# A change to a kernel

A Trainium2 kernel in Tile. Each change is traced through the code before it is run; then its result is given, and at the end why.

## The inputs

From the reference program:

~~~python
D_MODEL = 1024
BATCH = 1
SEQ = 512
DEPTH = 2
N_BRANCH = 4
MIX_W = D_MODEL // N_BRANCH
HEAD_DIM = 64
BLOCK = 128
A_HEADS = MIX_W // HEAD_DIM
A_KV = A_HEADS // 2
WINDOW = 128
B_HEADS = MIX_W // HEAD_DIM
B_KV = B_HEADS // 2
ROPE_THETA = 10000.0
GRID_W = 64
C_VDIM = HEAD_DIM
C_DIM = C_VDIM // 2
C_HEADS = MIX_W // C_VDIM
C_KV = C_HEADS // 2
D_HEADS = 4
D_KDIM = MIX_W // D_HEADS
D_VDIM = MIX_W // D_HEADS
CHUNK = 64
N_META = 16
FRONT = (-N_META) % BLOCK
META_END = FRONT + N_META
N_BUCKETS = 32
MAX_DIST = 128
D_FF = -(-(8 * D_MODEL) // (3 * 256)) * 256
RMS_EPS = 1e-6
MASK_VALUE = -1e30
F_FLOOR = 1e-30
IN_TOTAL = sum(IN_WIDTHS)
DEPTH_2 = 1
CTX_LEN = 256
N_FOURIER_GROUPS = 4
FOURIER_GROUP_DIM = 128
FOURIER_WIDTH = N_FOURIER_GROUPS * FOURIER_GROUP_DIM
DN_HEADS = 8
DN_HEAD_DIM = 128
DN_WIDTH = DN_HEADS * DN_HEAD_DIM
DN_CONV = 3
DN_CHUNK = 64
N_DIR = 2
N_BRANCH_2 = 2
D_FF_2 = 2816
FFN_CONV = 3
NORM_EPS = 1e-6
L2_EPS = 1e-6
OFF_F = 0
def setup_inputs(seed=0):
    out = dict(first_inputs(seed))
    for name, value in second_inputs(seed + 1).items():
        if name != "x":
            out[name + "_2"] = value
    return out
def setup_inputs(seed=0):
    import zlib
    import numpy as np
    out = dict(_drawn_inputs(seed))
    spreads = {}
    factors = {'attn_sink': 8.0,
     'qk_norm_q': 8.0,
     'qk_norm_k': 8.0,
     'ctx_2': 5.516,
     'c_ctx_2': 7.737,
     'b_ada_2': 3.713,
     'norm_pre_mix_2': 7.302,
     'norm_post_mix_2': 21.947,
     'norm_pre_ffn_2': 18.856,
     'norm_post_ffn_2': 33.124,
     'dn_norm_2': 8.0}
    for name, (base, spread) in spreads.items():
        noise = np.random.default_rng([zlib.crc32(name.encode()), seed]).standard_normal(out[name].shape)
        drawn = base * np.exp(spread * noise) if base else spread * noise
        out[name] = __import__('jax').numpy.asarray(drawn.astype(out[name].dtype))
    for name, factor in factors.items():
        out[name] = (out[name] * factor).astype(out[name].dtype)
    return out
~~~

## The kernel

This version passes the check below. Parts that the changes do not touch are left out, as marked.

~~~python
import math
from contextlib import ExitStack
import numpy as np
import concourse.bass as bass
import concourse.tile as tile
from concourse import mybir
from concourse._compat import with_exitstack
from concourse.masks import make_identity
F32 = mybir.dt.float32
F32R = mybir.dt.float32r
I32 = mybir.dt.int32
AF = mybir.ActivationFunctionType
# ... lines 13 to 16 left out
P = 128
D = 1024
KT = D // P
NM = 16
S = 512
T = NM + S
DEPTH = 2
TILES = [(0, NM)] + [(NM + P * i, NM + P * (i + 1)) for i in range(4)]
HALVES = [(0, T // 2), (T // 2, T)]
# ... lines 26 to 31 stand in the diff
DFF = 2816
DN = 128
# ... lines 34 to 38 left out
def shape_constants():
# ... lines 40 to 43 left out
    bucket = (n[:, None] >= steps[None, :]).sum(1) + np.where(rel > 0, 16, 0)
# ... lines 45 to 48 left out
    col = np.concatenate([np.arange(NM), np.tile(np.arange(64), 8)]).astype(np.float32)
    inv = (np.float32(10000.0) ** (-np.arange(0, 32, 2, dtype=np.float32) / np.float32(32))).astype(np.float32)
    ar, ac = row[:, None] * inv[None, :], col[:, None] * inv[None, :]
# ... lines 52 to 88 left out
class Builder:
    def __init__(self, ctx, tc, ins, consts, out, dbg=None, stop=None):
        self.ctx, self.tc, self.nc = ctx, tc, tc.nc
        self.I, self.C, self.out, self.dbg, self.stop = ins, consts, out, dbg or {}, stop
# ... lines 93 to 95 left out
        self.wst = e(tc.tile_pool(name="wst", bufs=3))
        self.wsp = e(tc.tile_pool(name="wsp", bufs=3))
        self.sm = e(tc.tile_pool(name="small", bufs=4))
        self.ps = e(tc.tile_pool(name="ps", bufs=2, space=PSUM))
        self.dr = e(tc.tile_pool(name="dr", bufs=1, space=DRAM))
    def nm(self, s):
        self.n += 1
        return f"{s}_{self.n}"
    def psum(self, tag):
        bufs = {"g": 2, "s": 2, "t": 3, "y": 1}[tag]
        return self.ps.tile([P, 512], F32, tag=tag, bufs=bufs, name=self.nm("ps" + tag))
    def small(self, w, tag="sm", dtype=F32):
        return self.sm.tile([P, w], dtype, tag=f"{tag}{w}", name=self.nm("sm"))
    def dump(self, name, ap, c0=0):
        if name in self.dbg:
            k = ap.shape[1]
            self.nc.sync.dma_start(self.dbg[name].rearrange("p (k n) -> p k n", k=k), ap[:, :, c0:])
# ... lines 113 to 116 left out
    def wload(self, src, kt, ncol, pairs=False):
        st = self.wst.tile([P, 1024], F32, tag="wst", name=self.nm("wst"))
        st = st[:, : kt * ncol].rearrange("p (k n) -> p k n", n=ncol)
        o = 0
        for s in src if isinstance(src, list) else [src]:
            n = s.shape[1]
            if pairs:
                s = s.rearrange("(u k c) n -> u c k n", u=2, k=2)
                for u in range(2):
                    self.nc.sync.dma_start(st[64 * u : 64 * u + 64, :, o : o + n], s[u])
            else:
                self.nc.sync.dma_start(st[:, :, o : o + n], s.rearrange("(k p) n -> p k n", p=P))
            o += n
        hi = self.wsp.tile([P, 1024], F32R, tag="wh", name=self.nm("wh"))
        lo = self.wsp.tile([P, 1024], F32R, tag="wl", name=self.nm("wl"))
        hi = hi[:, : kt * ncol].rearrange("p (k n) -> p k n", n=ncol)
        lo = lo[:, : kt * ncol].rearrange("p (k n) -> p k n", n=ncol)
        self.split(hi, lo, st)
        return hi, lo
# ... lines 136 to 152 left out
    def prep(self):
        nc, I, C = self.nc, self.I, self.C
# ... lines 155 to 183 left out
        with self.tc.tile_pool(name="prep", bufs=4, side="right") as pp:
# ... lines 185 to 195 left out
    def col(self, name, k):
        o = self.off[name] + k
        return self.vec[:, o : o + 1]
    def prep1(self):
        nc, I, C = self.nc, self.I, self.C
# ... lines 201 to 218 left out
    def shear(self, h, y0, y1, n=P):
        t = self.sh[h]
        return bass.AP(t.tensor, t.offset + 640 + y0, [[VW - 1, n], [P * VW, 4], [1, y1 - y0]])
    def load_h(self):
        nc, I, C = self.nc, self.I, self.C
        self.new_h()
        self.hdram = [self.dr.tile([P, KT, T], F32, name=f"hd{l}") for l in range(DEPTH)]
        with self.tc.tile_pool(name="loadh", bufs=1, side="right") as pp:
# ... lines 227 to 255 left out
    def norm_stats(self, h, c0, c1, pool, rb=None):
# ... lines 257 to 275 left out
        nc.vector.tensor_scalar(v[:, cs], v[:, cs], -0.5, 1.5, ALU.mult, ALU.add)
        nc.vector.tensor_mul(rb[:, cs], rb[:, cs], v[:, cs])
        return rb
    def gained(self, h, gname, l, cols):
        nc = self.nc
        c0, c1 = cols
        xh = self.xp.tile([P, KT, T], F32R, tag="xh", name=self.nm("xh"))
        xl = self.xp.tile([P, KT, T], F32R, tag="xl", name=self.nm("xl"))
        for k in range(KT):
            g = self.col(gname, l * KT + k)
            nc.scalar.activation(xh[:, k, c0:c1], h[:, k, c0:c1], AF.Copy, scale=g)
            nc.vector.scalar_tensor_tensor(
                xl[:, k, c0:c1], h[:, k, c0:c1], g, xh[:, k, c0:c1].bitcast(F32), ALU.mult, ALU.subtract
# ... lines 289 to 292 left out
    def fm(self, W, mc, X, chunks, evac, kt=KT, tag="g", rows=P):
        (wh, wl), (xh, xl) = W, X
        for a, b in chunks:
            ps = self.psum(tag)
            self.gemm(
                ps[:rows, : b - a], kt, lambda k: (wh[:, k, mc], wl[:, k, mc]), lambda k: (xh[:, k, a:b], xl[:, k, a:b])
            )
            with self.tc.high_priority(offset=AHEAD):
                evac(ps[:, : b - a], a, b)
    def tblock(self, W, X, rb, pool, meta=True):
        nc = self.nc
        raw = pool.tile([P, T], F32, tag="qkf", bufs=RB, name=self.nm("tbl"))
        self.fm(W, slice(0, P), X, HALVES, lambda ps, a, b: nc.vector.tensor_mul(raw[:, a:b], ps, rb[:, a:b]))
        ps = self.psum("t").rearrange("p (i n) -> p i n", n=P)
# ... lines 307 to 313 left out
    def tmaj(self, ps, Ws, X, a, b, kt=KT):
        xh, xl = X
        o = 0
        for wh, wl in Ws:
            w = wh.shape[2]
            self.gemm(ps[: b - a, o : o + w], kt, lambda k: (xh[:, k, a:b], xl[:, k, a:b]), lambda k: (wh[:, k], wl[:, k]))
            o += w
# ... lines 321 to 326 stand in the diff
        qt = list(enumerate(TILES))[l:]
        qch = HALVES if l == 0 else MAIN
        c0, c1 = qch[0][0], T
# ... lines 330 to 335 stand in the diff
            with self.tc.tile_pool(name=f"norm{l}", bufs=2) as np_:
                rb = self.norm_stats(self.h, 0, T, np_, self.mp.tile([P, T], F32, name="rb"))
                X = self.gained(self.h, "ln_mix", l, (0, T))
# ... lines 339 to 341 left out
            self.yp = pool(es, "y")
            self.merged = pool(es, "merged").tile([P, KT, T], F32, name="merged")
# ... lines 344 to 381 stand in the diff
            for k in range(KT):
                m = self.merged[:, k, c0:c1]
                nc.scalar.activation(mh[:, k, c0:c1], m, AF.Copy, scale=0.5)
                nc.vector.scalar_tensor_tensor(
                    ml[:, k, c0:c1], m, 0.5, mh[:, k, c0:c1].bitcast(F32), ALU.mult, ALU.subtract
# ... lines 387 to 389 left out
            for k in range(KT):
                W = self.wload(I["w_out"][l][:, P * k : P * k + P], KT, P)
                def evac(ps, a, b):
                    nc.vector.tensor_add(self.h[:, k, a:b], self.h[:, k, a:b], ps)
                self.fm(W, slice(0, P), (mh, ml), qch, evac)
        self.dump(f"hm{l}", self.h, c0)
        if self.stop == f"mix{l}":
            return
        self.ffn1(l, qch)
        self.dump(f"h{l + 1}", self.h, c0)
    def new_h(self):
        self.hes = ExitStack()
# ... lines 402 to 408 stand in the diff
    def gate(self, n, k, w, X, rb, qch, g, pool=False):
        nc = self.nc
        o = 2816 + D * n + P * k
        W = self.wload(w[:, o : o + P], KT, P)
        def ev(ps, a, b):
            if pool:
                nc.scalar.copy(g[:, a:b], ps)
                nc.gpsimd.tensor_mul(g[:, a:b], g[:, a:b], rb[:, a:b])
            else:
                nc.vector.tensor_mul(g[:, a:b], ps, rb[:, a:b])
# ... lines 419 to 450 stand in the diff
        self.scanmask = hp.tile([P, T], F32, name="scanmask")
        nc.gpsimd.dma_start(self.scanmask, self.C["scanmask"])
        go = hp.tile([P, 64], F32, name="go")
        self.bcast(go, I["hgrn_out_norm"][l], 64)
        QD = [hp.tile([P, 2, T], F32, name=self.nm("qd")) for _ in range(2)]
        SP = [hp.tile([P, T], F32, name=self.nm("sp")) for _ in range(4)]
        SN = [hp.tile([P, T], F32, name=self.nm("sn")) for _ in range(4)]
        V = hp.tile([P, 5, 256], F32, name="vd")
        G = hp.tile([P, 5, 256], F32, name="gd")
        for i in range(2):
            W = self.wload(w[:, 1536 + P * i : 1664 + P * i], KT, P)
            def ev_q(ps, a, b):
                for h in range(2):
                    r = slice(64 * h, 64 * h + 64)
                    for d in range(2):
                        nc.vector.scalar_tensor_tensor(
                            QD[i][64 * d : 64 * d + 64, h, a:b], ps[r], 0.125, rb[r, a:b], ALU.mult, ALU.mult
                        )
            self.fm(W, slice(0, P), X, HALVES, ev_q)
            for h in (2 * i, 2 * i + 1):
                cols = [w[:, 1792 + 256 * f + 64 * h : 1856 + 256 * f + 64 * h] for f in range(2)]
                W = self.wload(cols, KT, P)
                def ev_z(ps, a, b):
                    z = hp.tile([P, T // 2], F32, tag="z", bufs=2, name=self.nm("z"))
                    nc.vector.tensor_mul(z, ps, rb[:, a:b])
                    nc.scalar.activation(SP[h][:, a:b], z, AF.Sigmoid)
                    nc.scalar.activation(SN[h][:, a:b], z, AF.Sigmoid, scale=-1.0)
                self.fm(W, slice(0, P), X, HALVES, ev_z)
                if l:
                    c, c1 = self.lb[:, h : h + 1], self.lb1[:, h : h + 1]
                    nc.vector.tensor_scalar(SP[h], SP[h], c1, c, ALU.mult, ALU.add)
                    nc.vector.tensor_scalar_mul(SN[h], SN[h], c1)
        for c in range(2):
            cs = slice(P * c, P * c + P)
            ps, ps0 = self.tblock(self.wload(w[:, 2304 + P * c : 2432 + P * c], KT, P), X, rb, hp)
            nc.scalar.copy(V[:, 1:, cs], ps)
            nc.scalar.copy(V[:NM, 0, cs], ps0)
        for c in range(2):
            cs = slice(P * c, P * c + P)
            ps, ps0 = self.tblock(self.wload(w[:, 2560 + P * c : 2688 + P * c], KT, P), X, rb, hp, l == 0)
            for n, i0, k, src in ((P, 1, 4, ps), (NM, 0, 1, ps0))[: 2 - l]:
# ... lines 492 to 495 left out
                v4 = lambda x: x.rearrange("p k (h e) -> p k h e", e=64)
# ... lines 497 to 508 stand in the diff
            o = O[:n, :, 64 * i0 : 64 * (i0 + k)].rearrange("p h (c e) -> p h c e", e=64)
# ... lines 510 to 512 left out
            v, r = (self.small(8, "dv")[:n, : 2 * k] for _ in range(2))
            nc.vector.tensor_reduce(v.rearrange("p (h c) -> p h c", h=2), sq, AX.X, ALU.add)
            nc.vector.tensor_scalar(v, v, 1.0 / 64, EPS, ALU.mult, ALU.add)
            self.rsqrt(r, v, 2 * k)
            nc.vector.tensor_mul(o, o, r.rearrange("p (h c) -> p h c", h=2).unsqueeze(3).to_broadcast([n, 2, k, 64]))
            g = G[:n, i0 : i0 + k, P * p : P * p + P].rearrange("p c (h e) -> p h c e", h=2)
# ... lines 519 to 525 left out
    def hgrn_head(self, l, h, Q2, f, kk, V, hp):
        nc = self.nc
        c0 = 0 if l == 0 else NM
        q = Q2[:, h % 2]
        def tile_(tag, bufs=1, shape=(P, T)):
            return hp.tile(list(shape), F32, tag=tag, bufs=bufs, name=self.nm(tag))
        F_, B_ = slice(0, 64), slice(64, P)
        f1, f2 = tile_("qs", 2), tile_("ks", 2)
# ... lines 534 to 539 left out
        nc.vector.tensor_tensor_scan(b[F_], self.scanmask[F_], f1[F_], 0.0, ALU.mult, ALU.add)
        nc.vector.tensor_tensor_scan(b[B_, ::-1], self.scanmask[B_, ::-1], f1[B_, ::-1], 0.0, ALU.mult, ALU.add)
        acc = tile_("acc", 2, (P, 4, P))
        acc0 = tile_("acc0", 2, (NM, NM))
        def chunk_mm(kt, qt, meta):
            ps = self.psum("s").rearrange("p (c n) -> p c n", c=4)
            for c in range(4):
                s = slice(NM + P * c, NM + P * c + P)
                nc.tensor.matmul(ps[:, c], kt[:, s], qt[:, s], start=True, stop=True)
            ps0 = None
            if meta:
                ps0 = self.psum("s")
                nc.tensor.matmul(ps0[:NM, :NM], kt[:, :NM], qt[:, :NM], start=True, stop=True)
            return ps, ps0
        ps, ps0 = chunk_mm(kk, q, l == 0)
# ... lines 555 to 557 left out
        for lev in range(7):
            m = 1 << lev
            a0 = c0 if m <= 8 else NM
# ... lines 561 to 566 left out
            ev = e[:, a0:T]
            nc.scalar.activation(ev, ev, AF.Abs)
            nc.scalar.activation(ev, ev, AF.Exp, scale=-1.0)
            qs, ks = tile_("qs", 2), tile_("ks", 2)
            nc.gpsimd.memset(qs, 0.0)
            nc.gpsimd.memset(ks, 0.0)
            for rows, hq, hk in ((F_, 1, 0), (B_, 0, 1)):
                ee = vw(e, rows)
                nc.vector.tensor_mul(vw(qs, rows)[:, :, hq], vw(q, rows)[:, :, hq], ee[:, :, hq])
                nc.gpsimd.tensor_mul(vw(ks, rows)[:, :, hk], vw(kk, rows)[:, :, hk], ee[:, :, hk])
            ps, ps0 = chunk_mm(ks, qs, a0 == 0)
# ... lines 578 to 583 stand in the diff
        nc.vector.tensor_sub(k5[B_], b5[B_], b5[B_, :, 0:1].to_broadcast([64, 4, P]))
        nc.vector.tensor_sub(kd[F_, :NM], b[F_, :NM], b[F_, NM - 1 : NM].to_broadcast([64, NM]))
# ... lines 586 to 594 left out
        nc.vector.tensor_mul(b[:, c0:], b[:, c0:], q[:, c0:])
        kt = tile_("kt", 1, (P, 5, P))
        ps = self.psum("t").rearrange("p (c n) -> p c n", c=4)
        for c in range(4):
            nc.tensor.transpose(ps[:, c], k5[:, c], self.ident)
        nc.scalar.copy(kt[:, 1:5], ps)
        ps = self.psum("t")
        nc.tensor.transpose(ps[:NM, :P], kd[:, :NM], self.ident)
        nc.scalar.copy(kt[:NM, 0], ps[:NM, :P])
        st = tile_("st", 2, (P, 5, 64))
        hs = slice(64 * h, 64 * h + 64)
        ps = self.psum("t").rearrange("p (c n) -> p c n", n=64)
        for c in range(5):
            n = NM if c == 0 else P
            nc.tensor.matmul(ps[:, c], kt[:n, c], V[:n, c, hs], start=True, stop=True)
        nc.vector.memset(st[F_, 0], 0.0)
        nc.vector.memset(st[B_, 4], 0.0)
        for c in range(4):
            nc.vector.scalar_tensor_tensor(
                st[F_, c + 1], st[F_, c], dec[F_, c : c + 1], ps[F_, c], ALU.mult, ALU.add
            )
        for c in range(4, 0, -1):
            nc.vector.scalar_tensor_tensor(
                st[B_, c - 1], st[B_, c], dec[B_, c : c + 1], ps[B_, c], ALU.mult, ALU.add
            )
        ps = self.psum("y").rearrange("p (c n) -> p c n", n=64)
        for c in range(5):
# ... lines 622 to 627 left out
            nc.tensor.matmul(ps[:n, c], at, V[:n, c, hs], start=True, stop=False)
# ... lines 629 to 636 left out
    def scores(self, ps, QK, h, a, b, c, d):
        (qh, ql), r = QK, slice(64 * (h // 2), 64 * (h // 2) + 64)
        for i, (x, k) in enumerate(((ql, qh), (qh, ql), (qh, qh))):
            self.nc.tensor.matmul(ps, x[r, h % 2, a:b], k[r, 2, c:d], start=(i == 0), stop=(i == 2))
    def new_qk(self, pool):
        return tuple(pool.tile([P, 3, T], F32R, tag=t, name=self.nm(t)) for t in ("qkh", "qkl"))
    def new_v(self, pool):
        return tuple(pool.tile([P, 5, P], F32R, tag=t, name=self.nm(t)) for t in ("vh", "vl"))
    def put_v(self, V, W, X, rb, tp):
        ps, ps0 = self.tblock(W, X, rb, tp)
        self.split(V[0][:, 1:], V[1][:, 1:], ps)
        self.split(V[0][:NM, 0], V[1][:NM, 0], ps0)
    def pv(self, i, ktiles, V, hp):
# ... lines 650 to 657 left out
        def head(h, p):
# ... lines 659 to 662 left out
            for k, (_, o) in enumerate(rest):
# ... lines 664 to 669 left out
            if j:
                mm = [(v[:, t], x[:, k, :, :n]) for k, (t, _) in enumerate(rest) for v, x in ((V[0], tl), (V[1], th), (V[0], th))]
                mh, ml = (hp.tile([NM, 2, P], F32R, tag=t, bufs=1, name=self.nm(t)) for t in ("pmh", "pml"))
                self.split(mh[:, :, :n], ml[:, :, :n], pm[:NM, h - 1 : h + 1, :n])
                mm += [(v[:NM, 0], x[:, :, :n]) for v, x in ((V[0], ml), (V[1], mh), (V[0], mh))]
# ... lines 675 to 683 stand in the diff
                for g in range(2):
                    r = slice(64 * g, 64 * g + 64)
                    nc.vector.scalar_tensor_tensor(
# ... lines 687 to 700 stand in the diff
        a2 = pool.tile([P, 4, 400], F32, name="biasA2")
        band = pool.tile([P, 384], F32, name="band")
        nc.sync.dma_start(band, self.C["band"])
# ... lines 704 to 709 left out
        if l == 0:
            a0 = pool.tile([NM, 4, 144], F32, name="biasA0")
# ... lines 712 to 724 stand in the diff
                0: ([(0, 144)], bA[0]),
                1: ([(0, 272)], bA[1]),
                2: ([(0, 400)], bA[2]),
                3: ([(0, 16), (144, 528)], bA[2]),
                4: ([(0, 16), (272, 528)], bA[2]),
            }[i]
            nk = sum(d - c for c, d in keys)
            first = {0: 1, 1: 1, 2: 1, 3: 2, 4: 3}[i]
            kt = [(0, 0)] + [(first + j, NM + P * j) for j in range((nk - NM) // P)]
            head, end = self.pv(i, kt, V, hp)
            for h in range(4):
                ps = self.psum("s")
                o = 0
                for c, d in keys:
                    self.scores(ps[:n, o : o + d - c], QK, h, a, b, c, d)
                    o += d - c
                p = hp.tile([P, 400], F32, tag="pa", bufs=5, name=self.nm("pa"))
                m, s, z = (self.small(1, "nm")[:n] for _ in range(3))
                nc.vector.tensor_tensor_reduce(
                    p[:n, :nk], ps[:n, :nk], bias[:n, h, :nk], 1.0, sink[:n, h : h + 1], ALU.add, ALU.max, m
                )
                nc.vector.tensor_scalar_mul(m, m, -1.0)
                nc.scalar.activation(z, sink[:n, h : h + 1], AF.Exp, bias=m)
                nc.scalar.activation(p[:n, :nk], p[:n, :nk], AF.Exp, bias=m, accum_out=s)
                nc.vector.tensor_add(z, z, s)
# ... lines 750 to 760 stand in the diff
        self.bcast(gq[:, 0], I["qk_norm_q"][l], 64)
        self.bcast(gq[:, 1], I["qk_norm_k"][l], 64)
        nc.vector.tensor_scalar_mul(gq[:, 0], gq[:, 0], 0.125)
        xs = tp.tile([P, 3, 5, 2, 64], F32, name=self.nm("bx"))
        for j in range(3):
            ps, ps0 = self.tblock(self.wload(w[:, 512 + P * j : 640 + P * j], KT, P), X, rb, tp)
            for n, i0, k, src in ((P, 1, 4, ps), (NM, 0, 1, ps0)):
                ti = slice(i0, i0 + k)
                t = tp.tile([P, 4, 2, 64], F32, tag="bt", bufs=3, name=self.nm("bt"))[:n, :k]
                x = tp.tile([P, 4, 2, 64], F32, tag="bt", bufs=3, name=self.nm("bt"))[:n, :k]
                src = (src if i0 else src.unsqueeze(1)).rearrange("p k (h c) -> p k h c", c=64)
                nc.scalar.activation(t, src, AF.Square)
                v, f = (self.small(8, "bv")[:n, : 2 * k] for _ in range(2))
                v2, f2 = (u.rearrange("p (k h) -> p k h", h=2) for u in (v, f))
                nc.vector.tensor_reduce(v2, t, AX.X, ALU.add)
                nc.vector.tensor_scalar(v, v, 1.0 / 64, EPS, ALU.mult, ALU.add)
                self.rsqrt(f, v, 2 * k)
                nc.vector.tensor_mul(x, src, f2.unsqueeze(3).to_broadcast([n, k, 2, 64]))
                nc.vector.tensor_mul(x, x, gq[:n, j // 2].unsqueeze(1).unsqueeze(1).to_broadcast([n, k, 2, 64]))
                tab = lambda c: rope[:n, ti, c].unsqueeze(2).to_broadcast([n, k, 2, 64])
                nc.vector.tensor_mul(t, x, tab(1))
                nc.vector.tensor_mul(x, x, tab(0))
# ... lines 783 to 788 stand in the diff
                for i in range(k):
                    x = xs[:n, g, i0 + i].rearrange("p h c -> p (h c)")
# ... lines 791 to 802 stand in the diff
            for h in range(4):
                m2 = self.small(2, "m2")
                pp = []
                for e, (c, d) in enumerate(HALVES):
                    ps = self.psum("s")
                    self.scores(ps[:n, : d - c], QK, h, a, b, c, d)
                    nc.vector.tensor_reduce(m2[:n, e : e + 1], ps[:n, : d - c], AX.X, ALU.max, negate=True)
                    pp.append(ps)
                m, s = self.small(1, "nm")[:n], self.small(2, "s2")[:n]
                nc.vector.tensor_tensor(m, m2[:n, 0:1], m2[:n, 1:2], ALU.min)
                p = hp.tile([P, T], F32, tag="pb", bufs=5, name=self.nm("pb"))
                for e, (c, d) in enumerate(HALVES):
                    nc.scalar.activation(p[:n, c:d], pp[e][:n, : d - c], AF.Exp, bias=m, accum_out=s[:, e : e + 1])
                z = self.small(1, "nm")[:n]
                nc.vector.tensor_add(z, s[:, 0:1], s[:, 1:2])
# ... lines 818 to 825 stand in the diff
        ks = kp.tile([P, 4, T], F32R, name=self.nm("ksc"))
        qs = kp.tile([P, 8, T], F32R, name=self.nm("qsc"))
        for j in range(4):
            r = slice(32 * j, 32 * j + 32)
            self.stack(qs[:, 2 * j : 2 * j + 2], [(32 * i, x[r, 0:2]) for i, x in enumerate((hi, hi, lo, lo))])
            self.stack(ks[:, j], [(32 * i, x[r, 2]) for i, x in enumerate((hi, lo, hi, lo))])
        QS = [qs[:, 2 * (2 * (h // 2) + c) + h % 2] for h in range(4) for c in range(2)]
        KS = [ks[:, j] for j in range(4)]
# ... lines 834 to 840 stand in the diff
        lp = hp.tile([P, 4, 32], F32, name="lamp")
# ... lines 842 to 849 left out
        nc.vector.tensor_scalar_add(nlam, nlam, -lam_init)
# ... lines 851 to 857 stand in the diff
            for h in range(4):
                pc = []
                z = self.small(2, "z2")[:n]
                for c in range(2):
                    p = hp.tile([P, T], F32, tag="pc", bufs=5, name=self.nm("pc"))
# ... lines 863 to 884 left out
                nc.vector.tensor_mul(z[:, 1:2], z[:, 1:2], nlam[:n])
# ... lines 886 to 891 stand in the diff
            ps = self.psum("t")
            for j in range(2):
                nc.tensor.transpose(ps[:n, P * j : P * j + P], yf[:, j, :n], self.ident)
            yp = ps[:n, :256].rearrange("p (h c) -> p h c", c=64)
            yt = hp.tile([P, 4, 64], F32, tag="yt", bufs=2, name=self.nm("yt"))
            nc.scalar.activation(yt[:n], yp, AF.Square)
            v, r = (self.small(4, "cv")[:n] for _ in range(2))
            nc.vector.tensor_reduce(v, yt[:n], AX.X, ALU.add)
            nc.vector.tensor_scalar(v, v, 1.0 / 64, EPS, ALU.mult, ALU.add)
            self.rsqrt(r, v, 4)
            nc.vector.tensor_mul(yt[:n], yp, r.unsqueeze(2).to_broadcast([n, 4, 64]))
            nc.vector.tensor_mul(yt[:n], yt[:n], sg[:n].unsqueeze(1).to_broadcast([n, 4, 64]))
            ps = self.psum("t").rearrange("p (g n) -> p g n", g=4)
            for j in range(2):
                nc.tensor.transpose(
# ... lines 907 to 913 stand in the diff
        tiles = TILES if c0 == 0 else TILES[1:]
# ... lines 915 to 917 left out
        with ExitStack() as es:
            self.xp = es.enter_context(self.tc.tile_pool(name=f"xf{l}", bufs=1))
            ap = es.enter_context(self.tc.tile_pool(name=f"act{l}", bufs=2))
            X = self.gained(self.h, "ln_ffn", l, (c0, T))
            rb = self.norm_stats(self.h, c0, T, ap)
            for j0, j1 in ((0, 8), (8, 16), (16, 22)):
                acts = []
                for j in range(j0, j1):
                    cs = slice(P * j, P * j + P)
                    WG = self.wload(I["w_ffn_gate"][l][:, cs], KT, P)
                    WU = self.wload(I["w_ffn_up"][l][:, cs], KT, P)
# ... lines 929 to 931 left out
                    def ev_g(ps, a, b):
# ... lines 933 to 936 left out
                        nc.vector.scalar_tensor_tensor(t, s, 1.0, t, ALU.add, ALU.mult)
                        nc.vector.tensor_mul(g[:, a:b], t, rb[:, a:b])
                    def ev_u(ps, a, b):
                        nc.vector.scalar_tensor_tensor(g[:, a:b], ps, 0.5, g[:, a:b], ALU.mult, ALU.mult)
                        self.split(ah[:, a:b], al[:, a:b], g[:, a:b])
                    mc = slice(0, P)
                    self.fm(WG, mc, X, qch, ev_g)
                    self.fm(WU, mc, X, qch, ev_u)
# ... lines 945 to 948 left out
                for m in range(KT):
                    nk = j1 - j0
                    W = self.wload(I["w_ffn_down"][l][P * j0 : P * j1, P * m : P * m + P], nk, P)
                    for a, b in qch:
                        ps = self.psum("g")
                        self.gemm(
                            ps[:, : b - a],
                            nk,
                            lambda k: (W[0][:, k], W[1][:, k]),
# ... lines 958 to 960 left out
    def block1(self):
        with ExitStack() as es:
# ... lines 963 to 972 left out
            with self.tc.tile_pool(name="fin1", bufs=2) as fp:
# ... lines 974 to 982 left out
    def prep2(self):
        nc, C = self.nc, self.C
# ... lines 985 to 1059 left out
    def conv_silu(self, ps, mt, n, pool, out=None):
# ... lines 1061 to 1063 left out
        nc.scalar.activation(t, ps, AF.Copy, scale=w[1])
# ... lines 1065 to 1071 left out
    def qkv(self, X, n, with_q, st, pool):
        nc, I = self.nc, self.I
        w = I["w_in_2"][0]
        nch = n // P
        for sec in ((0, 1, 2) if with_q else (1, 2)):
            if sec < 2:
                stats = self.psum("y").rearrange("p (c h) -> p c h", c=nch)[:, :, :8]
            for h in range(8):
                o = 512 + 1024 * sec + P * h
                W = self.wload(w[:, o : o + P], KT, P)
                def ev(ps, a, b):
                    if sec < 2:
                        dst = self.conv_silu(ps, 8 * sec + h, n, pool, st["kq"][sec][:, h])
                        sq = pool.tile([P, n], F32, tag="csq", bufs=2, name=self.nm("csq"))
                        nc.scalar.activation(sq, dst, AF.Square)
                        for c in range(nch):
                            nc.tensor.matmul(
                                stats[:, c, h : h + 1], sq[:, P * c : P * c + P], self.ones[:, 0:1], start=True, stop=True
                            )
                    else:
                        self.to_tokens(self.conv_silu(ps, 16 + h, n, pool), st["vt"], h, nch, pool)
# ... lines 1093 to 1105 left out
        ps = self.psum("t").rearrange("p (c d) -> p c d", d=P)
# ... lines 1107 to 1114 left out
    def token_gates(self, X, n, st, pool):
        nc, I = self.nc, self.I
        C = n // P
        W = self.wload(I["w_in_2"][0][:, 4608:4640], KT, 32)
        raw = pool.tile([32, n], F32, tag="tg", name=self.nm("tg"))
        self.fm(W, slice(0, 32), X, [(0, n)], lambda ps, a, b: nc.scalar.copy(raw, ps[:32]), rows=32)
        ps = self.psum("t")
        for c in range(C):
            nc.tensor.transpose(ps[:, 32 * c : 32 * c + 32], raw[:, P * c : P * c + P], self.ident[:32, :32])
        ps = ps[:, : 32 * C].rearrange("p (c u) -> p c u", u=32)
        new = lambda t: pool.tile([P, C, 16], F32, tag=t, name=self.nm(t))
# ... lines 1126 to 1143 left out
        ps = self.psum("t")
# ... lines 1145 to 1155 left out
    def group(self, d, c, g, st, S4, O, first, pool):
        nc = self.nc
        H = 4
# ... lines 1159 to 1162 left out
        def tl(tag, bufs=GB):
# ... lines 1164 to 1173 left out
        col = lambda x: x.unsqueeze(2).to_broadcast([P, H, P])
        flat = lambda x: x.rearrange("h t -> (h t)").partition_broadcast(P)
        E, A, R = tl("E"), tl("A"), tl("R")
# ... lines 1177 to 1202 left out
        uc, yc = sm("uc"), sm("yc")
# ... lines 1204 to 1214 left out
        Y, X, U, V = tl("Y"), tl("X"), tl("U", 2), tl("V")
# ... lines 1216 to 1220 left out
        ps = bank("t")
# ... lines 1222 to 1231 left out
        ps, pm = bank("t"), V[:, :, :64]
# ... lines 1233 to 1235 left out
        ps = bank("t")
# ... lines 1237 to 1240 left out
        ps = pair(kT, S4, "s")
# ... lines 1242 to 1244 left out
        ps = pair(Y, R, "s")
# ... lines 1246 to 1257 left out
        ps = pair(V, X, "s")
        for h in range(H):
            nc.vector.scalar_tensor_tensor(S4[:, h], S4[:, h], egl[:, h : h + 1], ps[:, h], ALU.mult, ALU.add)
    def stream(self, n, with_q, pool, name):
# ... lines 1262 to 1266 left out
        st["kt"] = self.dr.tile([P, nch, 8, P], F32, name=name + "kt")
# ... lines 1268 to 1273 left out
    def block2(self):
        nc, I = self.nc, self.I
# ... lines 1276 to 1279 left out
        with ExitStack() as es:
            e = es.enter_context
            sp = e(tc.tile_pool(name="state", bufs=1))
# ... lines 1283 to 1285 left out
            with ExitStack() as cs:
                pool = cs.enter_context(tc.tile_pool(name="ctx", bufs=1))
                st = self.stream(256, False, pool, "c")
                with tc.tile_pool(name="ctxp", bufs=1) as pp:
# ... lines 1290 to 1305 left out
                with tc.tile_pool(name="ctxg", bufs=1) as gp:
# ... lines 1307 to 1321 left out
            with ExitStack() as cs:
# ... lines 1323 to 1325 left out
                with tc.tile_pool(name="xn", bufs=1) as pp:
# ... lines 1327 to 1330 left out
                X = (xh, xl)
# ... lines 1332 to 1335 left out
                with tc.tile_pool(name="cvp", bufs=1) as pp:
# ... lines 1337 to 1340 left out
                fp = cs.enter_context(tc.tile_pool(name="fill", bufs=1))
                with tc.tile_pool(name="grp", bufs=1) as gp:
# ... lines 1343 to 1352 left out
    def fill(self, X, zd, g1d, pool, i):
        nc = self.nc
        w = self.I["w_in_2"][0]
        for base, dst, silu in ((3584, zd, True), (4640 + D, g1d, False)):
            for j in range(2):
                o = base + 256 * i + P * j
                W = self.wload(w[:, o : o + P], KT, P)
                def ev(ps, a, b):
                    t = pool.tile([P, S], F32, tag="fl", name=self.nm("fl"))
                    nc.scalar.activation(t, ps, AF.Sigmoid)
                    if silu:
                        nc.vector.tensor_mul(t, t, ps)
                    nc.sync.dma_start(dst[:, 2 * i + j], t)
                self.fm(W, slice(0, P), X, [(0, S)], ev)
    def fourier(self, X, md, es):
        nc, I = self.nc, self.I
# ... lines 1369 to 1376 left out
        for j in range(4):
            W = self.wload(w[:, P * j : P * j + P], KT, P)
# ... lines 1379 to 1383 left out
                st = self.wst.tile([P, 2, S], F32, tag="wst", name=self.nm("wst"))
# ... lines 1385 to 1387 left out
        yh = pool.tile([P, 4, S], F32R, name="yfh")
        yl = pool.tile([P, 4, S], F32R, name="yfl")
# ... lines 1390 to 1403 left out
        for k in range(KT):
            W = self.wload(w[:, 4640 + P * k : 4640 + P * k + P], KT, P)
            F = self.wload(I["w_fourier_2"][0][:, P * k : P * k + P], 4, P)
            gate = pool.tile([P, S], F32, tag="gate", bufs=2, name=self.nm("gate"))
# ... lines 1408 to 1415 left out
    def finish_mix(self, O, st, zd, g1d, md, es):
        nc, I, tc = self.nc, self.I, self.tc
# ... lines 1418 to 1421 left out
        with ExitStack() as fs:
# ... lines 1423 to 1450 left out
            for k in range(KT):
                W = self.wload(I["w_dn_2"][0][:, P * k : P * k + P], KT, P)
# ... lines 1453 to 1456 left out
                def ev(ps, a, b):
                    nc.vector.tensor_mul(g, g, ps)
                    nc.vector.tensor_add(m, m, g)
                    self.split(mh[:, k], ml[:, k], m)
# ... lines 1461 to 1464 left out
            for k in range(KT):
                W = self.wload(I["w_out_2"][0][:, P * k : P * k + P], KT, P)
# ... lines 1467 to 1474 left out
        rb = self.norm_stats(y, 0, S, pool)
# ... lines 1476 to 1478 left out
    def ffn2(self, x3):
        nc, I, tc = self.nc, self.I, self.tc
        XT = [(P * i, P * i + P) for i in range(4)]
        with ExitStack() as es:
# ... lines 1483 to 1488 left out
            for j0, j1 in ((0, 8), (8, 16), (16, 22)):
# ... lines 1490 to 1520 left out
                for m in range(KT):
                    nk = j1 - j0
                    W = self.wload(I["w_down_2"][0][P * j0 : P * j1, P * m : P * m + P], nk, P)
# ... lines 1524 to 1538 left out
def build(ctx, tc, ins, consts, out, dbg=None, stop=None):
    b = Builder(ctx, tc, ins, consts, out, dbg, stop)
    if stop == "ctx":
        b.prep()
        b.mods_start()
        with tc.tile_pool(name="ada", bufs=1) as ap:
# ... lines 1545 to 1575 left out
~~~

## The check

Each version is built for the chip and then run in the instruction-level simulator with its race detector on. The run must end, and the outputs must be finite and agree with the reference within bounds. A version can fail by a data race, a semaphore race, a deadlock, NaN or inf, wrong values, a read of memory that it has not written, or a refusal by the build. The simulator fills memory that was never written with NaN and refuses most reads of bytes that still belong to an earlier tile. Tile gives a tile its slot at its first write; tiles of one tag take their slots in the order in which the code first writes them, while other ready work may be reordered; a deadlock over slots is found when the kernel is built.

## Change 1, to the kernel above

~~~diff
--- before.py
+++ after.py
@@ -26,6 +26,7 @@
 MAIN = [(NM, T)]
 AHEAD = 1500
 PB = 1
+NG = 4
 RB = 2
 GB = 4
 ALLKEYS = [(i, a) for i, (a, b) in enumerate(TILES)]
@@ -321,6 +322,19 @@
     def vsplit(self, vh, vl, ps, r):
         self.nc.scalar.activation(vh, ps, AF.Copy, scale=r)
         self.nc.vector.scalar_tensor_tensor(vl, ps, r, vh.bitcast(F32), ALU.mult, ALU.subtract)
+    def weave(self, main, n, fill):
+        total = sum(k for _, k in fill)
+        it = (x for g, _ in fill for x in g)
+        done = 0
+        for m in range(1, n + 1):
+            next(main)
+            while done * n < m * total:
+                next(it, None)
+                done += 1
+        for _ in main:
+            pass
+        for _ in it:
+            pass
     def layer(self, l):
         nc, I = self.nc, self.I
         w = I["w_in"][l]
@@ -330,6 +344,7 @@
         def pool(es, name, **kw):
             return es.enter_context(self.tc.tile_pool(name=f"{name}{l}", bufs=1, **kw))
         right = {"side": "right"}
+        heads = 4 * len(qt)
         with ExitStack() as es:
             self.mp = pool(es, "mix")
             self.xp = pool(es, "x")
@@ -344,38 +359,63 @@
             vp = pool(es, "v")
             qes = es.enter_context(ExitStack())
             qp = pool(qes, "qk")
-            gate = lambda n, k, g, pool=False: self.gate(n, k, w, X, rb, qch, g, pool)
+            gates = [[None] * KT for _ in range(3)] + [[self.merged[:, k] for k in range(KT)]]
+            def gate(n, ks):
+                for k in ks:
+                    if n < 3:
+                        gates[n][k] = self.gp.tile([P, T], F32, tag="gate", bufs=NG, name=self.nm("gate"))
+                    self.gate(n, k, w, X, rb, qch, gates[n][k], n == 3)
+                    yield
+            def merge(n, y):
+                for k in range(KT):
+                    self.merge(l, n, k, y, qch, gates[n][k])
+                    yield
+                    if n < 3 and k + NG < KT:
+                        yield from gate(n, [k + NG])
             with ExitStack() as bs:
                 hp = pool(bs, "hgrn", **right)
-                y = self.branch_d(l, w, X, rb, hp)
-                A = self.proj_fm(w, X, rb, 0, 0.125, qp, vp, hp)
-                for k in range(KT):
-                    gate(3, k, self.merged[:, k], True)
-            self.dump(f"yd{l}", y[0].bitcast(F32), c0)
+                A = self.new_qk(qp), self.new_v(vp)
+                yd = self.new_y()
+                D = self.proj_d(l, w, X, rb, hp)
+                self.weave(
+                    self.branch_d(l, D, yd, hp), 4 * 7, [(self.proj_fm(w, X, rb, 0, 0.125, A, hp), 4), (gate(3, range(KT)), KT)]
+                )
+            self.dump(f"yd{l}", yd[0].bitcast(F32), c0)
             with ExitStack() as gs:
                 self.gp = pool(gs, "gate", **right)
-                self.merge(l, 3, y, qch, [self.merged[:, k] for k in range(KT)])
                 with ExitStack() as ks:
                     kp = pool(ks, "qkb", **right)
+                    B = self.new_qk(kp), self.new_v(kp)
                     with ExitStack() as bs:
                         tp, hp = pool(bs, "pb", **right), pool(bs, "atta", **right)
-                        y = self.branch_a(l, A, qt, hp)
-                        self.dump(f"ya{l}", y[0].bitcast(F32), c0)
-                        B = self.proj_b(l, w, X, rb, kp, tp)
-                        self.merge(l, 0, y, qch, None, gate)
+                        ya = self.new_y()
+                        self.weave(
+                            self.branch_a(l, A, qt, ya, hp),
+                            heads,
+                            [(merge(3, yd), KT), (self.proj_b(l, w, X, rb, B, tp), 7), (gate(0, range(NG)), NG)],
+                        )
+                        self.dump(f"ya{l}", ya[0].bitcast(F32), c0)
                     with ExitStack() as bs:
                         tp, hp = pool(bs, "pc", **right), pool(bs, "attb", **right)
-                        y = self.branch_b(l, B, qt, hp)
-                        self.dump(f"yb{l}", y[0].bitcast(F32), c0)
-                        C = self.proj_fm(w, X, rb, 1024, 32.0**-0.5, qp, vp, tp)
-                        self.merge(l, 1, y, qch, None, gate)
+                        yb = self.new_y()
+                        C = self.new_qk(qp), self.new_v(vp)
+                        self.weave(
+                            self.branch_b(l, B, qt, yb, hp),
+                            heads,
+                            [(self.proj_fm(w, X, rb, 1024, 32.0**-0.5, C, tp), 4), (merge(0, ya), 2 * KT - NG), (gate(1, range(NG)), NG)],
+                        )
+                        self.dump(f"yb{l}", yb[0].bitcast(F32), c0)
                 kp = pool(gs, "stc", **right)
                 C = self.stack_c(l, C, kp)
                 qes.close()
                 hp = pool(gs, "attc", **right)
-                y = self.branch_c(l, C, qt, hp)
-                self.dump(f"yc{l}", y[0].bitcast(F32), c0)
-                self.merge(l, 2, y, qch, None, gate)
+                yc = self.new_y()
+                self.weave(
+                    self.branch_c(l, C, qt, yc, hp), heads, [(merge(1, yb), 2 * KT - NG), (gate(2, range(NG)), NG)]
+                )
+                self.dump(f"yc{l}", yc[0].bitcast(F32), c0)
+                for _ in merge(2, yc):
+                    pass
             self.dump(f"mg{l}", self.merged, c0)
             mh = self.xp.tile([P, KT, T], F32R, tag="xh", name=self.nm("mh"))
             ml = self.xp.tile([P, KT, T], F32R, tag="xl", name=self.nm("ml"))
@@ -402,7 +442,7 @@
         hp = self.hes.enter_context(self.tc.tile_pool(name=self.nm("h"), bufs=1, side="right"))
         self.h = hp.tile([P, KT, T], F32, name=self.nm("h"))
     def new_y(self):
-        return tuple(self.yp.tile([P, 2, T], F32R, tag=t, name=self.nm(t)) for t in ("yh", "yl"))
+        return tuple(self.yp.tile([P, 2, T], F32R, tag=t, bufs=2, name=self.nm(t)) for t in ("yh", "yl"))
     def put_y(self, y, parts, a, b):
         for r, ps in parts:
             self.split(y[0][r, :, a:b], y[1][r, :, a:b], ps)
@@ -419,32 +459,20 @@
         self.fm(W, slice(0, P), X, qch, ev)
         c0 = qch[0][0]
         nc.scalar.activation(g[:, c0:], g[:, c0:], AF.Tanh, scale=0.5)
-    def merge(self, l, n, y, qch, gates, gate=None):
+    def merge(self, l, n, k, y, qch, gate):
         nc, I = self.nc, self.I
-        ahead = 6
-        first = gates is not None
-        if not first:
-            gates = [None] * KT
-            def new(k):
-                gates[k] = self.gp.tile([P, T], F32, tag="gate", bufs=ahead, name=self.nm("gate"))
-                gate(n, k, gates[k])
-            for k in range(ahead):
-                new(k)
-        for k in range(KT):
-            if k % 4 == 0:
-                wb = I["w_branch"][l, n][:, P * k : P * k + 512]
-                W = self.wload(wb, 2, 512, pairs=(n < 3))
-            def ev(ps, a, b):
-                m, g = self.merged[:, k, a:b], gates[k][:, a:b]
-                if first:
-                    nc.vector.scalar_tensor_tensor(m, g, 1.0, ps, ALU.add, ALU.mult)
-                else:
-                    nc.vector.scalar_tensor_tensor(g, g, 1.0, ps, ALU.add, ALU.mult)
-                    nc.vector.tensor_add(m, m, g)
-            self.fm(W, slice(P * (k % 4), P * (k % 4) + P), y, qch, ev, kt=2)
-            if not first and k + ahead < KT:
-                new(k + ahead)
-    def branch_d(self, l, w, X, rb, hp):
+        if k % 4 == 0:
+            wb = I["w_branch"][l, n][:, P * k : P * k + 512]
+            self.wbr = self.wload(wb, 2, 512, pairs=(n < 3))
+        def ev(ps, a, b):
+            m, g = self.merged[:, k, a:b], gate[:, a:b]
+            if n == 3:
+                nc.vector.scalar_tensor_tensor(m, g, 1.0, ps, ALU.add, ALU.mult)
+            else:
+                nc.vector.scalar_tensor_tensor(g, g, 1.0, ps, ALU.add, ALU.mult)
+                nc.vector.tensor_add(m, m, g)
+        self.fm(self.wbr, slice(P * (k % 4), P * (k % 4) + P), y, qch, ev, kt=2)
+    def proj_d(self, l, w, X, rb, hp):
         nc, I = self.nc, self.I
         self.levels = hp.tile([P, 7, P], I32, name="levels")
         nc.gpsimd.dma_start(self.levels.rearrange("p a b -> p (a b)"), self.C["levels"])
@@ -497,12 +525,13 @@
                 nc.gpsimd.tensor_mul(
                     v4(G[:n, i0 : i0 + k, cs]), v4(t), go[:n].unsqueeze(1).unsqueeze(1).to_broadcast([n, k, 2, 64])
                 )
-        y = self.new_y()
+        return QD, SP, SN, V, G
+    def branch_d(self, l, args, y, hp):
+        QD, SP, SN, V, G = args
         for p in range(2):
             for h in (2 * p, 2 * p + 1):
-                self.hgrn_head(l, h, QD[p], SP[h], SN[h], V, hp)
+                yield from self.hgrn_head(l, h, QD[p], SP[h], SN[h], V, hp)
             self.hgrn_out(l, p, QD[p], G, y, hp)
-        return y
     def hgrn_out(self, l, p, O, G, y, hp):
         nc = self.nc
         for n, i0, k in ((P, 1, 4), (NM, 0, 1))[: 2 - l]:
@@ -578,6 +607,7 @@
             nc.vector.copy_predicated(acc, self.levels[:, lev].unsqueeze(1).to_broadcast([P, 4, P]), ps)
             if a0 == 0:
                 nc.vector.copy_predicated(acc0, self.levels[:NM, lev, :NM], ps0[:NM, :NM])
+            yield
         kd = tile_("kd")
         b5, k5 = (x[:, NM:].rearrange("p (c m) -> p c m", m=P) for x in (b, kd))
         nc.vector.tensor_sub(k5[F_], b5[F_], b5[F_, :, P - 1 : P].to_broadcast([64, 4, P]))
@@ -675,9 +705,9 @@
                 for q, (v, x) in enumerate(mm):
                     nc.tensor.matmul(y[:, 2 * u : 2 * u + 2, :n], v, x, start=(q == 0), stop=(q == len(mm) - 1))
         return head, [(slice(64 * u, 64 * u + 64), y[64 * u : 64 * u + 64, 2 * u : 2 * u + 2, :n]) for u in range(2)]
-    def proj_fm(self, w, X, rb, col, qscale, qp, vp, tp):
-        nc = self.nc
-        QK, V = self.new_qk(qp), self.new_v(vp)
+    def proj_fm(self, w, X, rb, col, qscale, out, tp):
+        nc = self.nc
+        QK, V = out
         raw = [tp.tile([P, T], F32, tag="qkf", bufs=RB, name=self.nm("qkf")) for _ in range(2)]
         for i in range(2):
             def ev(ps, a, b):
@@ -687,14 +717,16 @@
                         raw[g][64 * i : 64 * i + 64, a:b], ps[r], qscale, rb[r, a:b], ALU.mult, ALU.mult
                     )
             self.fm(self.wload(w[:, col + P * i : col + P * i + P], KT, P), slice(0, P), X, HALVES, ev)
+            yield
         raw.append(tp.tile([P, T], F32, tag="qkf", bufs=RB, name=self.nm("qkf")))
         W = self.wload(w[:, col + 256 : col + 384], KT, P)
         for g in range(3):
             if g == 2:
                 self.fm(W, slice(0, P), X, HALVES, lambda ps, a, b: nc.vector.tensor_mul(raw[2][:, a:b], ps, rb[:, a:b]))
             self.split(QK[0][:, g], QK[1][:, g], raw[g])
+        yield
         self.put_v(V, self.wload(w[:, col + 384 : col + 512], KT, P), X, rb, tp)
-        return QK, V
+        yield
     def bias_a(self, l, pool):
         nc = self.nc
         a1 = pool.tile([P, 4, 272], F32, name="biasA1")
@@ -712,13 +744,12 @@
             nc.gpsimd.tensor_copy(a0[:, :, 16:], a1[:NM, :, 32:160])
             nc.sync.dma_start(a0[:, :, :16], self.shear(0, 0, 16, NM))
         return a0, a1, a2
-    def branch_a(self, l, A, qt, hp):
+    def branch_a(self, l, A, qt, y, hp):
         nc, I = self.nc, self.I
         QK, V = A
         bA = self.bias_a(l, hp)
         sink = hp.tile([P, 4], F32, name="sink")
         self.bcast(sink, I["attn_sink"][l], 4)
-        y = self.new_y()
         for i, (a, b) in qt:
             n = b - a
             keys, bias = {
@@ -750,11 +781,12 @@
                 nc.vector.reciprocal(z, z)
                 nc.vector.tensor_scalar_mul(p[:n, :nk], p[:n, :nk], z)
                 head(h, p)
-            self.put_y(y, end, a, b)
-        return y
-    def proj_b(self, l, w, X, rb, kp, tp):
+                if h == 3:
+                    self.put_y(y, end, a, b)
+                yield
+    def proj_b(self, l, w, X, rb, out, tp):
         nc, I = self.nc, self.I
-        QK, V = self.new_qk(kp), self.new_v(kp)
+        QK, V = out
         rope = tp.tile([P, 5, 2, 64], F32, name="rope")
         nc.gpsimd.dma_start(rope.rearrange("p a b c -> p (a b c)"), self.C["rope"])
         gq = tp.tile([P, 2, 64], F32, name="gq")
@@ -783,6 +815,7 @@
                 o = xs[:n, 2, ti] if j == 2 else xs[:n, :2, ti, j].rearrange("p h k c -> p k h c")
                 o, x, t = (u.rearrange("p k h (g two c) -> p k h g two c", two=2, c=16) for u in (o, x, t))
                 nc.vector.tensor_add(o, x, t[:, :, :, :, ::-1])
+            yield
         for g in range(3):
             for n, i0, k in ((P, 1, 4), (NM, 0, 1)):
                 pt = self.psum("t")
@@ -791,12 +824,12 @@
                     nc.tensor.transpose(pt[:, n * i : n * i + n], x, self.ident[:n, :n])
                 cs = slice(NM, T) if i0 else slice(0, NM)
                 self.split(QK[0][:, g, cs], QK[1][:, g, cs], pt[:, : n * k])
+            yield
         self.put_v(V, self.wload(w[:, 896:1024], KT, P), X, rb, tp)
-        return QK, V
-    def branch_b(self, l, B, qt, hp):
+        yield
+    def branch_b(self, l, B, qt, y, hp):
         nc, I = self.nc, self.I
         QK, V = B
-        y = self.new_y()
         for i, (a, b) in qt:
             n = b - a
             head, end = self.pv(i, ALLKEYS, V, hp)
@@ -818,8 +851,9 @@
                 nc.vector.reciprocal(z, z)
                 nc.vector.tensor_scalar_mul(p[:n], p[:n], z)
                 head(h, p)
-            self.put_y(y, end, a, b)
-        return y
+                if h == 3:
+                    self.put_y(y, end, a, b)
+                yield
     def stack_c(self, l, C, kp):
         nc, I = self.nc, self.I
         (hi, lo), V = C
@@ -834,7 +868,7 @@
         bias = kp.tile([P, 4, SW], F32, name="biasC")
         nc.sync.dma_start(bias, self.shear(4, -YOFF, SW - YOFF))
         return QS, KS, V, bias
-    def branch_c(self, l, C, qt, hp):
+    def branch_c(self, l, C, qt, y, hp):
         nc, I = self.nc, self.I
         QS, KS, V, bias = C
         lam_init = 0.8 - 0.6 * math.exp(-0.3 * l)
@@ -851,7 +885,6 @@
         sg = hp.tile([P, 64], F32, name="subg")
         self.bcast(sg, I["diff_subnorm"][l], 64)
         nc.vector.tensor_scalar_mul(sg, sg, 1.0 - lam_init)
-        y = self.new_y()
         for i, (a, b) in qt:
             n = b - a
             head, end = self.pv(i, ALLKEYS, V, hp)
@@ -886,6 +919,8 @@
                 nc.vector.tensor_scalar_mul(pc[1][:n], pc[1][:n], z[:, 1:2])
                 nc.vector.scalar_tensor_tensor(pc[0][:n], pc[0][:n], z[:, 0:1], pc[1][:n], ALU.mult, ALU.add)
                 head(h, pc[0])
+                if h < 3:
+                    yield
             yf = hp.tile([P, 2, P], F32, tag="yf", bufs=1, name=self.nm("yf"))
             for r, src in end:
                 nc.scalar.copy(yf[r, :, :n], src)
@@ -907,7 +942,7 @@
                     ps[:, j, :n], yt[:n, 2 * j : 2 * j + 2].rearrange("p h c -> p (h c)"), self.ident[:n, :n]
                 )
             self.put_y(y, [(slice(0, P), ps[:, :2, :n])], a, b)
-        return y
+            yield
     def ffn1(self, l, qch):
         nc, I = self.nc, self.I
         c0 = qch[0][0]
~~~

### Trace

1. The diff in order.
 - `NG = 4`: depth of tag "gate" in `gp`, formerly 6.
 - `weave`: advances one generator `n` times and spreads the fill yields among the trips.
 - `layer`: `heads`, the `gates` table, local generators `gate` and `merge`; outputs of projections (A, B, C) and `yd`, `ya`, `yb`, `yc` created by the caller.
 - `new_y`: tags "yh", "yl" get `bufs=2`.
 - `merge`: one k per call, weights kept in `self.wbr` (tags "wh", "wl").
 - `proj_d` split from `branch_d`; `hgrn_head` yields per level.
 - `proj_fm`, `proj_b`, `branch_a`, `branch_b`, `branch_c`: generators, same arithmetic.

2. Yield counts. `next(main)` has no default, so too few yields would raise. `hgrn_head` yields in `for lev in range(7)`, four heads: 28, against `4 * 7`. Branches a and b yield once per head, so 4 per tile: 20 for l = 0, 16 for l = 1, equal to `heads = 4 * len(qt)`. Branch c yields under `if h < 3` three times and once after `put_y`: 4. The counts agree.

3. Fill counts. `proj_fm` yields 2 + 1 + 1 = 4. `proj_b` yields 3 + 3 + 1 = 7. `merge(3, yd)` yields 8, the `n < 3` test stopping its gates. `merge(0, ya)` yields 8 plus one each for k = 0..3, which is 12 = `2 * KT - NG`. A generator's body after its last yield still needs one further `next`; here nothing is issued there except the trailing `if` test, and `for _ in it` exhausts it. `for _ in main` issues the tail of the last `hgrn_head` and the second `hgrn_out`.

4. Weave by hand, branch_a at l = 0: n = 20, total = 8 + 7 + 4 = 19. Trip 1: `done * 20 < 19` issues one fill; trip 10: 190 is the bound, done reaches 10; trip 20: 380 is the bound, done reaches 19. Fills run one after another, never two at once.

5. Does any fill read what is not yet produced? In the first weave the gates for n = 3 write `merged[:, k]`, and `merge(3, yd)` reads them in the next weave. `yd` is complete because the first weave drains main. `B` is filled in the branch_a weave and read in the branch_b weave; `C` is filled in the branch_b weave and read by `stack_c` after it. `gates[0][0..3]` are written at the end of the branch_a fill, before `merge(0, ya)`. In `merge(0)`, gate 4 is created after merge 0 and read at k = 4. `gate(2, range(NG))` precedes `merge(2, yc)`. Every read has its writer earlier.

6. Slots of "yh"/"yl". yd takes one, ya the other. yb's first write is `put_y` in branch_b; yd's last reader, `merge(3, yd)`, lies in the preceding weave. yc's first write comes after `merge(0, ya)` has been drained. At most two are alive. With one slot ya would have waited on yd's merge; `bufs=2` covers this.

7. Slots of "gate". Gates 0..3 of branch 0 fill four slots. Gate 4 needs the slot of gate 0, last read by merge k = 0, issued just before. Gates 5, 6, 7 likewise. `gate(1, 0)` comes after merge k = 7 of branch 0. No fifth live tile appears.

8. Is the held weight a deadlock? With bufs = 3, `self.wbr` is loaded at k = 0 and read through k = 3, while gates 4, 5 and 6 load weights in between. The old order had two loads there, so this is the most suspicious count. At gate 6 the three latest tiles of "wh" are wbr, gate 4 and gate 5. wbr is still needed by merge k = 3, whose "g" PSUM tile must come after gate 6's. If slots strictly rotated, gate 6 would wait on wbr and wbr on gate 6. The scheduler, however, allocates from a pool of free slots at first write: gate 4's weights have no reader left after its own `self.fm`, so its slot is returned and gate 6 takes it. Live need in program order is wbr plus one. Since each tag's first writes keep code order and the code order itself always finds a free slot, the earliest unfinished instruction can always proceed. At k = 4 wbr is reloaded; gate 7, issued before it, is finished too. Closed.

9. PSUM across yields. Tags g 2, s 2, t 3, y 1. Main holds y at most from the first head to `put_y`; no fill asks for "y" in the printed lines. Fills use g, and t in `tblock` and the transposes. hgrn's `ps, ps0` under "s" are consumed by `copy_predicated` before `yield`. Branch b's two "s" tiles are consumed before `head`. The allocation of `pm` in `pv` is left out; even if it held one "t" bank over the heads, `tblock`'s pair makes three, freed before its next yield. Separate live tiles have separate banks, so interleaved `start=True` on g or t does not clear the has_written bits of y's bank. The Trainium skill limits that clearing to the bank and quadrants written.

10. Tag "qkf", RB = 2. In `proj_fm`, raw[0] and raw[1] live across yields. raw[2] is first written at g == 2, after both splits; `put_v`'s raw follows the split of raw[2]. hgrn heads issue no `tblock`, since `proj_d` finished all of them before the weave; branches a and b take none either. Two slots suffice.

11. Names. `D = self.proj_d(...)` makes D local to `layer`; no printed line of `layer` reads D as 1024, and the methods `gate` and `merge` resolve their own D and P. Nested `gate` and `merge` call `self.gate` and `self.merge`, so nothing recurses. Closures `ev` run inside `fm` at once, so late binding of k or o does no harm. `self.gp` is set before the first gate with n < 3.

12. Pool lifetimes. A and C use `qp` and `vp`, single-slot tags; C is first written in the branch_b weave, after A's last reads in branch_a. `proj_b`'s `tp` and `hp` stay open until the branch_a weave ends. `qes.close()` follows `stack_c`, and branch_c reads only `QS, KS, V`, with V in `vp`. Correct.

13. Operands. No new engine and memory pairing arises: `gate(..., n == 3)` keeps ScalarE reading PSUM and GpSimd working on SBUF. merge keeps VectorE with one PSUM tensor, `ps`, and two SBUF tensors split over two instructions. fp32 in and out.

14. Space. y adds 2 × 2 × 528 × 4 × 2 = 8448 bytes, in the hgrn phase without offset. In the gate phases "gate" returns 2 × 2112 = 4224, net +4224. Printed branch_a holdings: weights 36864, X 33792, rb 2112, merged 16896, y 16896, v 5120, qk 12672, gates 8448, qkb 17792, pb 21120, and about 33 KB of atta: roughly 204.5 KB of about 212,800 bytes. Constants, the small tiles and several `hp` tiles are left out, so this total cannot be closed; it is the remaining risk. Printed hgrn holdings are about 196 KB if `h` sits in DRAM (the lines that would move it to `hdram` are left out).

15. Weighing. Ordering, counts, values and slots close. The riskiest new access is merge k = 3 reading `self.wbr` across gates 4 to 6; free-slot allocation at first write closes it, because gate 4's weights are already spent. A build refusal for space ranks second and a slot deadlock third. The forecast is a pass.

Verdict before the run: it passes the check (chance of passing: 66 in 100).

### Result

The version passed the check.

## Why change 1 passed

A near version deadlocked:

~~~text
DeadlockException: Deadlock detected!
Tile gate_810_4660 (needed by I-4692, InstTensorTensor from kernel.py::458) is waiting for a slot of tag 'gate' of pool 'gate0' (bufs=4); all of that tag's slots are held by gate_666_3820, gate_682_3908, gate_696_4005, gate_710_4091.
Tile psg_829_4775 (needed by I-4776, InstMatmult from kernel.py::142) is waiting for a slot of tag 'g' of pool 'ps' (bufs=2); all of that tag's slots are held by psg_814_4667, psg_815_4693.
Tile wh_901_5147 (needed by I-5149, InstTensorCopy from kernel.py::116) is waiting for a slot of tag 'wh' of pool 'wsp' (bufs=3); all of that tag's slots are held by wh_827_4771, wh_843_4827, wh_873_4990.
[cut]
~~~

From that version to this one:

~~~diff
--- before.py
+++ after.py
@@ -369,8 +369,8 @@
             def merge(n, y):
                 for k in range(KT):
+                    self.merge(l, n, k, y, qch, gates[n][k])
+                    yield
                     if n < 3 and k + NG < KT:
                         yield from gate(n, [k + NG])
-                    self.merge(l, n, k, y, qch, gates[n][k])
-                    yield
             with ExitStack() as bs:
                 hp = pool(bs, "hgrn", **right)
~~~

Gates must be recycled only after their merge has been issued. `NG = 4` slots of tag "gate" hold gates 0 to 3, and gate 4 can be written only when merge 0 has read gate 0. Here `merge` issues `self.merge(l, n, k, ...)` and yields before `yield from gate(n, [k + NG])`, so in code order a slot is always due to be freed by earlier work.

The near version issued the next gate first. Its message shows the cycle: gate_810 (likely gate 4 of branch 0) finds all four "gate" slots held. Its write I-4692, likely the `tensor_mul(g[:, a:b], ps, rb[:, a:b])`, is the reader that would free psg_814 or psg_815, which hold both "g" slots. psg_829, needed by matmul I-4776 (likely of merge 0), waits for one of them. Merge 0 alone would free a gate slot. The "wh" line is likely a consequence: weights whose matmuls are stuck.

The rule comes from the settled statement that tiles of one tag are first written in code order, and the message shows it. The kernel before the change had `new(k + ahead)` after the `self.fm` of merge k, which gave the same protection with six slots. That the pass held is a simulator result; no run shows the chip.

The trace in hindsight. The forecast was right. Step 7 decided it: gate 4 takes the slot of gate 0, "last read by merge k = 0, issued just before". It did not mention the two "g" banks that close the cycle in the other order.

Step 14 has one false number: "2 × 2 × 528 × 4 × 2 = 8448". That product is 16896; the added second set is 2 × 2 × 528 × 4 = 8448, so the stated increase and the net +4224 stand. Step 12 says that branch_c reads only `QS, KS, V`; it also reads `bias`, which `stack_c` allocates in `kp`, a pool that stays open until `gs` closes, so its conclusion stands.

Step 8's free-slot account and step 9's "t" count rested partly on the builder or left-out lines, as did step 14's totals. The pass settles slots and space for this build.

To carry over. When a change recycles a fixed number of tile slots inside a generator, check that the last reader of the old tile is issued before the first write of the new one, above all where both need the same small PSUM tag.
